# A change to a kernel

A Trainium2 kernel in Tile. Each change is traced through the code before it is run; then its result is given, and at the end why.

## The inputs

From the reference program:

~~~python
D_MODEL = 1024
BATCH = 1
SEQ = 256
DEPTH = 1
CONV_WIDTH = 512
CONV_KERNEL = 31
N_HEADS = 8
QK_NOPE_DIM = 64
QK_ROPE_DIM = 32
V_HEAD_DIM = 64
Q_LORA_RANK = 384
KV_LORA_RANK = 256
ROPE_THETA = 10000.0
Q_BLOCK = 128
QK_HEAD_DIM = QK_NOPE_DIM + QK_ROPE_DIM
MLA_WIDTH = N_HEADS * V_HEAD_DIM
D_FF = 2816
FFN_KERNEL = 3
N_BRANCHES = 2
NORM_EPS = 1e-6
IN_SPLITS = (2 * CONV_WIDTH, Q_LORA_RANK, KV_LORA_RANK, QK_ROPE_DIM, N_BRANCHES * D_MODEL)
D_IN = 2 * CONV_WIDTH + Q_LORA_RANK + KV_LORA_RANK + QK_ROPE_DIM + N_BRANCHES * D_MODEL
DEPTH_2 = 2
CHUNK = 64
RMS_EPS = 1e-6
POOL_WINDOWS = (2, 4, 8, 16)
N_POOL_GROUPS = len(POOL_WINDOWS)
POOL_WIDTH = D_MODEL // 2
POOL_GROUP = POOL_WIDTH // N_POOL_GROUPS
CONV_CH = D_MODEL // 2
CONV_K = 3
MIX_IN0 = POOL_WIDTH + 3 * CONV_CH
HEAD_DIM = 64
N_Q_HEADS = D_MODEL // HEAD_DIM
N_KV_HEADS = 2
Q_PER_KV = N_Q_HEADS // N_KV_HEADS
WINDOW = 128
WINDOW_CHUNKS = -(-WINDOW // CHUNK)
N_BUCKETS = 32
MAX_DISTANCE = 128
def setup_inputs(seed=0):
    out = dict(first_inputs(seed))
    for name, value in second_inputs(seed + 1).items():
        if name != "x":
            out[name + "_2"] = value
    return out
def setup_inputs(seed=0):
    import zlib
    import numpy as np
    out = dict(_drawn_inputs(seed))
    spreads = {}
    factors = {'conv_ln_b': 2.702,
     'q_norm_g': 8.0,
     'kv_norm_g': 3.246,
     'ev_norm_ffn_2': 3.09,
     'od_norm_mix_2': 3.952,
     'od_sinks_2': 64.0,
     'od_b_o_2': 10.242,
     'od_norm_ffn_2': 2.67,
     'final_norm_2': 23.222,
     'od_b_qkv_2': 3.76}
    for name, (base, spread) in spreads.items():
        noise = np.random.default_rng([zlib.crc32(name.encode()), seed]).standard_normal(out[name].shape)
        drawn = base * np.exp(spread * noise) if base else spread * noise
        out[name] = __import__('jax').numpy.asarray(drawn.astype(out[name].dtype))
    for name, factor in factors.items():
        out[name] = (out[name] * factor).astype(out[name].dtype)
    return out
~~~

## The kernel

This version passes the check below. Parts that the changes do not touch are left out, as marked.

~~~python
import math
from collections import deque
from contextlib import ExitStack
import numpy as np
import concourse.bass as bass
import concourse.bacc as bacc
import concourse.tile as tile
from concourse import mybir
from concourse.bass_utils import run_bass_kernel_spmd
F32 = mybir.dt.float32
F32R = mybir.dt.float32r
I32 = mybir.dt.int32
AF = mybir.ActivationFunctionType
ALU = mybir.AluOpType
AX = mybir.AxisListType
PSUM = bass.MemoryType.PSUM
T = 256
D = 1024
KD = 8
FF = 2816
KF = 22
FE = 3584
NE = 8
H1 = 8
EPS = 1e-6
BAND = 384
TWO_PI = 6.283185307179586
C1 = 6.28125
C2 = 0.0019350051879882812
C3 = TWO_PI - C1 - C2
NCAP = 128
WARM = (25, 8, 0)
N_MORE = 6
N_BRIEF = 20
N_LATE = 20
LEAD0 = 7
LEAD1 = 14
N_HALF = 5
N_LO = 3
WHOLE = 128
AHEAD = 3
NBG = 5
PG = 8
HASTE = 300
CONV_FIRST = 14
CONV_UQ = 2
BRIEF = {"late_sq", "late_y", "late_S", "late_St", "late_xe", "late_h", "late_ht", "late_o", "hl", "bias", "xqh", "xql", "K", "Q", "gate", "V", "P", "cy", "csq"}
PLAIN = {("conv_in", 0), ("conv_in", 1)} | {("gates", i) for i in range(PG)}
N_MM = 5
N_RAW = 6
N_PAIR = 24
def _tiles(w, cols, k0=0, kn=None):
    kt = w.shape[0] // 128
    kn = kt if kn is None else kn
    v = w.reshape(kt, 128, w.shape[1])[k0:k0 + kn][:, :, cols]
    return np.ascontiguousarray(v.transpose(1, 0, 2)).reshape(128, -1)
def _span(a, n):
    return np.arange(a, a + n)
def _perm_heads():
    return np.concatenate([np.concatenate([_span(64 * i, 64), _span(64 * (8 + i), 64)]) for i in range(8)])
def _dense_chunks():
    out = []
    def full(name, tag, k, starts, n=256):
        for s in starts:
            out.append((name, tag, _span(s, n), 0, k))
    for a in (0, 512, 256, 768):
        full("w_in", "conv_in", 8, [a])
    kr = 1664
    swap = np.concatenate([_span(kr + 16, 16), _span(kr, 16)])
    rope = np.concatenate([_span(kr - 64, 64), _span(kr, 32), swap])
    qkv = np.concatenate([_span(1024, 640), rope])
    for i in range(3):
        out.append(("w_in", "lat", qkv[256 * i:256 * i + 256], 0, 8))
    for half in range(2):
        cols = []
        for h in range(4 * half, 4 * half + 4):
            b = 96 * h
            cols += [_span(b, 96), _span(b + 80, 16), _span(b + 64, 16)]
        out.append(("w_uq", "uq", np.concatenate(cols), 0, 3))
    kn = np.concatenate([_span(128 * h, 64) for h in range(8)])
    vn = kn + 64
    out.append(("w_ukv", "ukv", np.concatenate([kn, vn]), 0, 2))
    full("w_in", "gates", 8, [1696 + 256 * i for i in range(8)])
    full("w_conv_out", "conv_out", 4, [0, 512], 512)
    full("w_mla_out", "mla_out", 4, [0, 512], 512)
    full("w_out", "out1", 8, [0, 256, 512, 768])
    for i in range(11):
        full("w_ffn_up", "ffn1", 8, [256 * i, FF + 256 * i])
    def down(name, tag):
        for c in range(4):
            for k0, kn in ((0, 8), (8, 8), (16, 6)):
                out.append((name, tag, _span(256 * c, 256), k0, kn))
    down("w_ffn_down", "down1")
    full("ev_w_in_2", "ev_in", 8, [0, 256, 1024, 1536, 1280, 1792, 512, 768])
    full("ev_w_out_2", "ev_out", 8, [0, 256, 512, 768])
    for i in range(11):
        full("ev_ffn_gate_2", "ffn2", 8, [256 * i])
        full("ev_ffn_up_2", "ffn2", 8, [256 * i])
    down("ev_ffn_down_2", "down2")
    out.append(("od_w_qkv_2", "kv", _span(1024, 256), 0, 8))
    q = _perm_heads()
    for i in range(4):
        out.append(("od_w_qkv_2", "q", q[256 * i:256 * i + 256], 0, 8))
    full("od_w_o_2", "od_out", 8, [0, 256, 512, 768])
    return out
CHUNKS = _dense_chunks()
SIZES = [len(c[2]) * c[4] for c in CHUNKS]
STARTS = np.concatenate([[0], np.cumsum(SIZES)]).astype(np.int64) * 128
_VECS = [
    ("norm1_g", 8), ("conv_dw_w", 124), ("conv_dw_b", 4), ("conv_ln_g", 4), ("conv_ln_b", 4),
    ("b_conv_out", 8), ("q_norm_g", 3), ("kv_norm_g", 2), ("norm2_g", 8), ("ffn_dw_w", 132),
    ("ffn_dw_b", 44), ("norm_f_g", 8), ("ev_norm_mix_2", 8), ("ev_pool_scale_2", 4),
    ("ev_conv_w_2", 12), ("ev_norm_ffn_2", 8), ("od_norm_mix_2", 8), ("b_q", 8), ("b_kv", 2),
    ("od_b_o_2", 8), ("od_norm_ffn_2", 8), ("od_router_2", 64), ("trig", 3), ("count", 64),
]
POFF = {}
NP = 0
for _n, _c in _VECS:
    POFF[_n] = (NP, _c)
    NP += _c
def _vec(a):
    a = np.asarray(a)
    a = a.reshape(-1, a.shape[-1])
    r, c = a.shape
    return np.ascontiguousarray(a.reshape(r, c // 128, 128).transpose(2, 1, 0)).reshape(128, -1)
def _trig_columns():
    inv = (1.0 / (np.float32(10000.0) ** (np.arange(0, 32, 2, dtype=np.float32) / np.float32(32)))).astype(np.float32)
    p = np.arange(128)
    freq = inv[p % 16]
    turn = np.where(p < 96, 0.25, np.where(p < 112, 0.5, 0.0)).astype(np.float32)
    phase = (turn.astype(np.float64) * TWO_PI).astype(np.float32)
    return np.stack([freq, turn, phase], 1).astype(np.float32)
def _counts():
    t = np.arange(16, dtype=np.float32) + 1
    rows = [np.float32(1.0) / np.minimum(t, np.float32(w)) for w in (2, 4, 8, 16)]
    return np.broadcast_to(np.concatenate(rows).astype(np.float32), (128, 64))
def _buckets():
    nb, ex = 16, 8
    rel = np.arange(BAND) - 255
    n = np.abs(rel)
    nf = np.maximum(n, 1).astype(np.float32)
    large = ex + (np.log(nf / np.float32(ex)) / np.float32(math.log(128 / ex)) * np.float32(nb - ex)).astype(np.int32)
    large = np.minimum(large, nb - 1)
    b = np.where(rel > 0, nb, 0) + np.where(n < ex, n, large)
    return (np.arange(32)[:, None] == b[None, :]).astype(np.float32)
def _at(j, part):
    if part == 4:
        return 6 * j + 8 if j < 6 else 40
    return part + (6 * j - 2 if j else 0)
def _square_consts():
    i = np.eye(128, dtype=np.float32)
    u = np.triu(np.ones((128, 128), np.float32), 1)
    j = np.broadcast_to(np.arange(1, 129, dtype=np.float32), (128, 128))
    return np.concatenate([i, u, j], 1)
# ... lines 155 to 190 left out
class Stream:
    def __init__(self, k, srcs, plain):
        self.k, self.srcs, self.plain, self.wide, self.lead = k, srcs, plain, None, LEAD0
        self.loaded = self.split = self.used = 0
        self.halves = [(i, q) for i, (_, n) in enumerate(srcs) for q in range(1 if i in plain else -(-n // 1024))]
        self.raw, self.parts = {}, {}
    def load(self, upto):
        nc = self.k.nc
        while self.loaded < min(upto, len(self.srcs)):
            i = self.loaded
            ap, n = self.srcs[i]
            more = self.wide is not None and (i - self.wide) % (N_RAW + N_MORE) < N_MORE
            t = (self.k.more if more else self.k.raw).tile([128, 2048], F32, name="raw")
            nc.sync.dma_start(t[:, :n], ap)
            self.raw[i] = t
            self.loaded += 1
    def halve(self):
# ... lines 208 to 210 left out
        self.load(i + 1)
        t, n = self.raw[i], self.srcs[i][1]
        if i in self.plain:
            self.parts[i] = [(t, None, n)]
# ... lines 215 to 217 left out
        if q == 0:
            self.hi = self.k.whi.tile([128, 2048], F32R, name="whi")
            self.lo = self.k.wlo.tile([128, 2048], F32R, name="wlo")
# ... lines 221 to 227 left out
    def next(self, kn):
        i = self.used
        self.load(i + self.lead)
        while self.split < len(self.halves) and (self.halves[self.split][0] <= i or self.ahead(i) < AHEAD):
            self.halve()
        self.used += 1
        cols = self.srcs[i][1] // kn
        out = []
        for hi, lo, n in self.parts.pop(i):
            out += [(hi[:, c:c + cols], lo if lo is None else lo[:, c:c + cols]) for c in range(0, n, cols)]
        return out
    def ahead(self, i):
        return sum(len(v) for j, v in self.parts.items() if j > i)
class Act:
    def __init__(self, tiles):
        self.p = tiles
    def __getitem__(self, i):
        return self.p[i // 2][:, i % 2]
class Body:
    def __init__(self, tc, ctx, aps, dbg=None, stop=None):
        self.tc, self.nc, self.ctx, self.a, self.dbg_aps, self.stop = tc, tc.nc, ctx, aps, dbg or {}, stop
        self.bg = deque()
    def dbg(self, name, act, n=128):
        if name in self.dbg_aps:
            for i, t in enumerate(act.p):
                t = t if t.dtype == F32 else t.bitcast(F32)
                self.nc.gpsimd.dma_start(self.dbg_aps[name][:n, 2 * i:2 * i + 2], t[:n])
    def par(self, name, i=0, n=1):
        s, _ = POFF[name]
        return self.vecs[:, s + i:s + i + n]
    def pair(self, name, dt=F32, shape=(128, 2, 256)):
        return (self.bp if name in BRIEF and self.bp else self.pp).tile(list(shape), dt, name=name, tag="pair")
    def act(self, name, n, dt=F32):
        return Act([self.pair(name, dt) for _ in range(n // 2)])
    def parts(self, name, n=8):
        return self.act(name + "h", n, F32R), self.act(name + "l", n, F32R)
    def row(self, name, shape=(128, 256), dt=F32):
        return self.rp.tile(list(shape), dt, name=name, tag="row")
    def small(self, name, n):
        return self.sm.tile([128, n], F32, name=name, tag=f"s{n}")
    def bank(self, shape=(128, 2, 256), name="mm", bufs=N_MM):
        return self.ps.tile(list(shape), F32, name=name, bufs=bufs)
    def aux(self, shape=(128, 2, 256)):
        return self.bank(shape, "aux", 8 - N_MM)
    def run_bg(self, n=1):
        for _ in range(n):
            while self.bg:
                g = self.bg[0]
                if next(g, "end") == "end":
                    self.bg.popleft()
                    continue
                self.bg.rotate(-1)
                break
    def drain_bg(self):
        while self.bg:
            self.run_bg()
    def mm(self, out, a, b, start, stop):
        self.nc.tensor.matmul(out, a, b, start=start, stop=stop, skip_group_check=True)
    def warm(self, n):
        if n:
            ps = self.aux((128, 128))
            for _ in range(n):
                self.mm(ps, self.ones, self.ones, True, True)
    def next(self, kn):
        self.w = self.st.next(kn)
    def mm3(self, ps, kn, nf, x, k0=0, first=True, last=True, c0=0):
        for k, (hi, lo) in enumerate(self.w):
            xh, xl = (None, None) if lo is None else (x[0][k0 + k], x[1][k0 + k])
            for f in range(nf):
                cs = slice(c0 + 128 * f, c0 + 128 * f + 128)
                if lo is None:
                    self.mm(ps[:, f], hi[:, cs], x[2][k0 + k], first and k == 0 and f == 0, last and k == kn - 1)
                    continue
                self.mm(ps[:, f], hi[:, cs], xh, first and k == 0 and f == 0, False)
                self.mm(ps[:, f], hi[:, cs], xl, False, False)
                self.mm(ps[:, f], lo[:, cs], xh, False, last and k == kn - 1)
    def dense(self, x, kn=8, c0=0, new=True, k0=0):
        if new:
            self.next(kn)
        ps = self.bank()
        self.mm3(ps, kn, 2, x, k0, c0=c0)
        return ps
    def halve(self, h, l, src, scale=None):
        nc = self.nc
        if scale is None:
            nc.scalar.activation(h, src, AF.Copy)
            nc.vector.tensor_sub(l, src, h.bitcast(F32))
        else:
            nc.scalar.activation(h, src, AF.Identity, scale=scale)
            nc.vector.scalar_tensor_tensor(l, src, scale, h.bitcast(F32), op0=ALU.mult, op1=ALU.subtract)
    def halve_scaled(self, dst, j, src, name):
        for f in range(2):
            self.halve(dst[0][2 * j + f], dst[1][2 * j + f], src[:, f], self.par(name, 2 * j + f))
    def stat(self):
        return {"acc": self.pair("acc"), "n": 0}
    def stat_add(self, s, v):
        nc = self.nc
        if s["n"] == 0:
            nc.scalar.activation(s["acc"], v, AF.Square)
        else:
            sq = self.pair("sq")
            nc.scalar.activation(sq, v, AF.Square)
            nc.vector.tensor_add(s["acc"], s["acc"], sq)
        s["n"] += 1
    def total(self, tiles):
        ps = self.aux()
        for i, t in enumerate(tiles):
            self.mm(ps[:, 0], self.ones, t, i == 0, i == len(tiles) - 1)
        return ps[:, 0]
    def sums(self, tiles):
        ps = self.aux((128, 2, 2))
        for b in range(2):
            for i, t in enumerate(tiles):
                self.mm(ps[:, b], t[:, 128 * b:128 * b + 128], self.ones[:, :2], i == 0, i == len(tiles) - 1)
        return ps[:, :, 0]
    def inv_rms(self, ps, n=D):
        r = self.small("r", 2)
        self.nc.scalar.activation(r, ps, AF.Sqrt, scale=1.0 / n, bias=self.eps)
        self.nc.vector.reciprocal(r, r)
        return r
    def spread(self, name, r, keep=True):
        nc = self.nc
        d, ps = self.row("diag"), self.aux()[:, 0]
        for b in range(2):
            ts = slice(128 * b, 128 * b + 128)
            nc.vector.tensor_scalar(d[:, ts], self.ident, r[:, b:b + 1], None, op0=ALU.mult)
            self.mm(ps[:, ts], self.ones, d[:, ts], True, True)
        if not keep:
            return ps
        t = self.row(name)
        nc.scalar.activation(t, ps, AF.Copy)
        return t
    def stat_rms(self, s):
        return self.spread("rstd", self.inv_rms(self.sums([s["acc"][:, 0], s["acc"][:, 1]])))
    def both(self, t):
        return t[:, None, :].to_broadcast([128, 2, 256])
    def body(self):
        tc, nc, ctx, a = self.tc, self.nc, self.ctx, self.a
        self.n_raw = N_RAW
        pool = lambda n, b, **kw: ctx.enter_context(tc.tile_pool(name=n, bufs=b, **kw))
        self.cp = pool("cp", 1)
        self.raw, self.whi, self.wlo = pool("rawp", self.n_raw), pool("whip", N_LO), pool("wlop", N_LO)
        self.sm, self.rp, self.pp = pool("sm", 8), pool("rp", 8), pool("pp", N_PAIR)
        self.brief = ExitStack()
        self.wp = self.brief.enter_context(tc.tile_pool(name="wp", bufs=1))
        self.bp = self.brief.enter_context(tc.tile_pool(name="bp", bufs=N_BRIEF))
        self.ps = pool("psp", 1, space=PSUM)
        self.dram = pool("dramp", 1, space=bass.MemoryType.DRAM)
        ctx.enter_context(tc.manual_schedule(engines={mybir.EngineType.SP}))
        wd, we = a["w_dense"], a["w_exp"]
        srcs = [(bass.AP(tensor=wd.tensor, offset=wd.offset + int(s), ap=[[z, 128], [1, z]]), z)
                for s, z in zip(STARTS, SIZES)]
        srcs += [(we[e, i], 2048) for e in range(NE) for i in range(42)]
        plain = {i for i, c in enumerate(CHUNKS) if (c[1], sum(d[1] == c[1] for d in CHUNKS[:i])) in PLAIN}
        self.st = Stream(self, srcs, plain)
        self.x = self.act("x", 8)
        self.vecs = self.cp.tile([128, NP], F32, name="vecs")
        nc.scalar.dma_start(self.vecs, a["vecs"])
        for i in range(4):
            nc.sync.dma_start(self.x.p[i], a["x_t"][:, 512 * i:512 * i + 512].rearrange("p (k t) -> p k t", t=T))
        self.sq = self.cp.tile([128, 384], F32, name="squares")
        nc.gpsimd.dma_start(self.sq, a["squares"])
        self.ident, self.upper, self.iota = (self.sq[:, 128 * i:128 * i + 128] for i in range(3))
        self.ones = self.cp.tile([128, 128], F32, name="ones")
        nc.vector.memset(self.ones, 1.0)
        self.eps = self.cp.tile([128, 1], F32, name="eps")
        nc.vector.memset(self.eps, EPS)
        self.st.load(3)
        self.identr = self.cp.tile([128, 128], F32R, name="identr")
        self.warm(WARM[0])
        self.first_norm()
        for f in (self.block1, self.ffn1, self.even, self.ffn2, self.odd, self.moe):
            f()
            if self.stop == f.__name__:
                return
    def first_norm(self):
        nc = self.nc
        s = self.stat()
        xg, xf = self.act("xg", 8), self.act("xf", 8)
        for f in range(8):
            nc.scalar.activation(xg[f], self.x[f], AF.Identity, scale=self.par("norm1_g", f))
        for p in self.x.p:
            self.stat_add(s, p)
        self.xg = None, None, xg
        self.rstd = self.stat_rms(s)
        h, l = self.parts("xn")
        for i in range(4):
            nc.vector.tensor_mul(xf.p[i], xg.p[i], self.both(self.rstd))
            self.halve(h.p[i], l.p[i], xf.p[i])
        self.xn = h, l, xf
        nc.vector.tensor_copy(self.identr, self.ident)
        self.trig()
    def trig(self):
        nc = self.nc
        pi = self.row("posi", dt=I32)
        nc.gpsimd.dma_start(pi, self.a["pos"].partition_broadcast(128).rearrange("p a t -> p (a t)"))
        self.tg = self.row("trig")
        ang, n = self.tg, self.row("turns")
        nc.vector.tensor_copy(n, pi)
        nc.vector.tensor_scalar(ang, n, self.par("trig", 0), None, op0=ALU.mult)
        nc.vector.tensor_scalar(n, ang, 1.0 / TWO_PI, self.par("trig", 1), op0=ALU.mult, op1=ALU.add)
        nc.vector.tensor_scalar(n, n, 12582912.0, None, op0=ALU.add)
        nc.vector.tensor_scalar(n, n, -12582912.0, None, op0=ALU.add)
        for c in (C1, C2, C3):
            nc.vector.scalar_tensor_tensor(ang, n, -c, ang, op0=ALU.mult, op1=ALU.add)
        nc.vector.tensor_scalar(ang, ang, self.par("trig", 2), None, op0=ALU.add)
        nc.vector.tensor_scalar(ang, ang, -3.1415925, 3.1415925, op0=ALU.max, op1=ALU.min)
        nc.scalar.activation(ang, ang, AF.Sin)
    def block1(self):
        nc = self.nc
        u = self.wp.tile([128, 4, 286], F32, name="wide")
        self.wide = u
        nc.gpsimd.memset(u[:, :, :15], 0.0)
        nc.gpsimd.memset(u[:, :, 271:], 0.0)
        for i in range(2):
            x = self.xn if i else self.xg
            val, gate, z = self.dense(x), self.dense(x), self.pair("z")
            y = u[:, 2 * i:2 * i + 2, 15:271]
            if i == 0:
                nc.vector.tensor_mul(y, val, self.both(self.rstd))
                nc.vector.tensor_mul(z, gate, self.both(self.rstd))
                val, gate = y, z
            gated = nc.scalar.activation(z, gate, AF.Sigmoid)
            nc.vector.tensor_mul(y, val, z)
        with self.tc.issue_after(gated.ins):
            nc.scalar.activation(self.small("warm", 1), self.eps, AF.Sqrt)
        conv = self.conv31(u)
        step = lambda n: [next(conv) for _ in range(n)]
        lat, lp, sq = self.act("lat", 6), self.parts("lat", 6), self.act("lsq", 6)
        kr, t = self.pair("kr"), self.pair("krt")
        def latent(name, a, b):
            r = self.spread("lr", self.inv_rms(self.sums([sq[k] for k in range(a, b)]), 128 * (b - a)), False)
            for k in range(a, b):
                nc.vector.scalar_tensor_tensor(lat[k], lat[k], self.par(name + "_norm_g", k - a), r,
                                               op0=ALU.mult, op1=ALU.mult)
                self.halve(lp[0][k], lp[1][k], lat[k])
        for i in range(2):
            nc.scalar.activation(lat.p[i], self.dense(self.xn), AF.Copy)
            nc.scalar.activation(sq.p[i], lat.p[i], AF.Square)
        latent("q", 0, 3)
        p = self.dense(self.xn)
        nc.scalar.activation(lat[4], p[:, 0], AF.Copy)
        nc.scalar.activation(sq[4], lat[4], AF.Square)
        nc.vector.tensor_mul(t[64:96, 0], p[64:96, 1], self.tg[64:96])
        nc.vector.tensor_mul(t[64:96, 1], p[96:, 1], self.tg[96:])
        latent("kv", 3, 5)
        self.K, self.Q = self.act("K", 8), self.act("Q", 8)
        for r in (slice(64, 96), slice(96, 128)):
            nc.vector.tensor_add(kr[r, 1], t[64:96, 0], t[64:96, 1])
        for k in self.K.p:
            nc.scalar.activation(k[64:], kr[64:, 1:2].to_broadcast([64, 2, 256]), AF.Copy)
        gates = self.act("gate", 16)
        self.gate_i = 0
        def gate():
            p = self.dense(self.xn)
            nc.scalar.activation(gates.p[self.gate_i], p, AF.Copy)
            self.gate_i += 1
            self.run_bg(NBG)
# ... lines 486 to 499 left out
        V = []
# ... lines 501 to 517 left out
        for _ in range(8):
            gate()
        self.drain_bg()
        self.dbg("ch", self.conv[0])
# ... lines 522 to 539 left out
        self.dbg("x1", self.x)
    def project(self, y, gname, bias=None):
        s, xn = self.stat(), self.parts("xn")
        for j in range(4):
            self.residual(j, self.dense(y), s, xn, gname, bias)
        self.rstd, self.xn = self.stat_rms(s), xn
    def residual(self, j, ps, s, xn, gname, bias=None):
        nc = self.nc
        x = self.x.p[j]
        if bias is None:
            nc.vector.tensor_add(x, ps, x)
        else:
            for f in range(2):
                nc.vector.scalar_tensor_tensor(x[:, f], ps[:, f], self.par(bias, 2 * j + f), x[:, f],
                                               op0=ALU.add, op1=ALU.add)
        self.stat_add(s, x)
        if xn is not None:
            self.halve_scaled(xn, j, x, gname)
    def conv31(self, u):
        nc = self.nc
        y = self.act("cy", 4)
        n = 0
        for c in range(4):
# ... lines 563 to 572 left out
        for p in y.p:
            nc.vector.tensor_sub(p, p, self.both(mu))
        sq = self.act("csq", 4)
        for p, q in zip(y.p, sq.p):
            nc.scalar.activation(q, p, AF.Square)
# ... lines 578 to 583 left out
        for c in range(4):
            nc.scalar.activation(y[c], y[c], AF.Silu, scale=self.par("conv_ln_g", c), bias=self.par("conv_ln_b", c))
        yield
        for i in range(2):
            self.halve(self.conv[0].p[i], self.conv[1].p[i], y.p[i])
    def mla(self, V, o):
        nc = self.nc
        scale = 96.0 ** -0.5
        P, PT, R = {}, {}, {}
        po = None
        def scores(h):
# ... lines 595 to 601 left out
            for q in range(2):
                self.last_exp = nc.scalar.activation(p[:, q], ps[:, q], AF.Exp, bias=mx[:, q:q + 1], scale=scale,
                                                     accum_out=mx[:, 2 + q:3 + q])
            if h % 2 == 0:
# ... lines 606 to 608 left out
        def turn(h):
            ps = self.aux()
            for k in range(2):
                for q in range(2):
                    nc.tensor.transpose(ps[:, k, 128 * q:128 * q + 128], P[h][:, q, 128 * k:128 * k + 128], self.ident)
            t = self.pair("PT")
            nc.scalar.activation(t, ps, AF.Copy)
            PT[h] = t
# ... lines 617 to 634 left out
    def out_bank(self):
        ps = self.aux((128, 512))
        return ps[:, :256].rearrange("p (b h c) -> p b h c", b=2, h=2), ps[:, 256:]
    def turn_out(self, o, i, po, turned, r):
        nc = self.nc
        t = self.row("oq")
        nc.vector.tensor_tensor(t.rearrange("p (a c) -> p a c", c=64), po.rearrange("p b h c -> p (b h) c"),
                                r[:, :, None].to_broadcast([128, 4, 64]), op=ALU.mult)
        for b in range(2):
            nc.tensor.transpose(turned[:, 128 * b:128 * b + 128], t[:, 128 * b:128 * b + 128], self.ident)
        self.halve(o[0][i], o[1][i], turned)
    def ffn_mul(self, g, u):
        h, l = self.pair("hh", F32R), self.pair("hl", F32R)
        self.nc.vector.tensor_mul(g, g, u)
        self.halve(h, l, g)
        self.hid[0].p.append(h)
        self.hid[1].p.append(l)
    def down(self, done):
        for j in range(4):
            ps = self.bank()
            for k0, kn in ((0, 8), (8, 8), (16, 6)):
                self.next(kn)
                self.mm3(ps, kn, 2, self.hid, k0, k0 == 0, k0 == 16)
            done(j, ps)
    def ffn1(self):
# ... lines 660 to 662 left out
        for i in range(11):
            ys = []
            for part in range(2):
# ... lines 666 to 668 left out
                for f in range(2):
                    t = 22 * part + 2 * i + f
                    w = lambda j: self.par("ffn_dw_w", 3 * t + j)
                    nc.scalar.activation(y[:, f], z[:, f], AF.Identity, scale=w(1), bias=self.par("ffn_dw_b", t))
                    nc.vector.scalar_tensor_tensor(y[:, f, 1:], z[:, f, :255], w(0), y[:, f, 1:],
                                                   op0=ALU.mult, op1=ALU.add)
# ... lines 675 to 682 left out
        def done(j, ps):
            self.residual(j, ps, s, None, None)
            for f in (2 * j, 2 * j + 1):
                nc.scalar.activation(x2[f], self.x[f], AF.Identity, scale=self.par("norm_f_g", f))
            self.halve_scaled(xn, j, x2.p[j], "ev_norm_mix_2")
            self.stat_add(s2, x2.p[j])
# ... lines 689 to 701 left out
    def even(self):
# ... lines 703 to 708 left out
        ping = [self.wp.tile([128, 272], F32, name=f"ping{i}") for i in range(2)]
# ... lines 710 to 712 left out
        for i in range(2):
            p = self.dense(self.xn)
            nc.vector.tensor_mul(u[:, 2 * i:2 * i + 2, 16:272], p, rb)
        def pool():
            for g in range(4):
                ug = u[:, g, :272]
                for n in range(g + 1):
                    src, d = (ping[(n + 1) % 2] if n else ug), ping[n % 2]
                    nc.vector.tensor_add(d[:, 16:], src[:, 16:], src[:, 16 - (1 << n):272 - (1 << n)])
                yield
                t = self.row("pl")
                nc.vector.scalar_tensor_tensor(t, d[:, 16:], 0.5 ** (g + 1), ug[:, 16:],
                                               op0=ALU.mult, op1=ALU.subtract)
                nc.vector.tensor_mul(t[:, :16], d[:, 16:32], self.par("count", 16 * g, 16))
                nc.vector.tensor_sub(t[:, :16], t[:, :16], ug[:, 16:32])
                yield
                ps = self.aux()
                self.mm(ps[:, 0], pw[:, g], t, True, True)
                self.halve(y[0][g], y[1][g], ps[:, 0], self.par("ev_pool_scale_2", g))
                yield
        self.bg.append(pool())
        self.bias_table()
        cs = []
        for i in range(2):
            z, t, c = self.pair("z"), self.pair("t"), self.pair("c")
            nc.vector.tensor_mul(z, self.dense(self.xn), rb)
            self.run_bg(2)
            nc.vector.tensor_mul(t, self.dense(self.xn), rb)
            nc.vector.tensor_mul(z, z, t)
            for f in range(2):
                w = lambda j: self.par("ev_conv_w_2", 3 * (2 * i + f) + j)
                nc.scalar.activation(c[:, f], z[:, f], AF.Identity, scale=w(2))
                nc.vector.scalar_tensor_tensor(c[:, f, 1:], z[:, f, :255], w(1), c[:, f, 1:], op0=ALU.mult, op1=ALU.add)
                nc.vector.scalar_tensor_tensor(c[:, f, 2:], z[:, f, :254], w(0), c[:, f, 2:], op0=ALU.mult, op1=ALU.add)
            cs.append(c)
            self.run_bg(2)
        for i in range(2):
            t = self.pair("t")
            nc.vector.tensor_mul(t, self.dense(self.xn), rb)
            nc.vector.tensor_mul(t, t, cs[i])
            self.halve(y[0].p[2 + i], y[1].p[2 + i], t)
            self.run_bg(2)
        self.drain_bg()
        self.dbg("yh", y[0])
        self.project(y, "ev_norm_ffn_2")
        self.dbg("x3", self.x)
    def ffn2(self):
        nc = self.nc
        rb = self.both(self.rstd)
        self.hid = Act([]), Act([])
        for i in range(11):
            g, u = self.pair("y"), self.pair("z")
            nc.vector.tensor_mul(g, self.dense(self.xn), rb)
            nc.scalar.activation(g, g, AF.Silu)
            nc.vector.tensor_mul(u, self.dense(self.xn), rb)
            self.ffn_mul(g, u)
        s, xn = self.stat(), self.parts("xq")
        self.bias_load()
        self.down(lambda j, ps: self.residual(j, ps, s, xn, "od_norm_mix_2"))
        self.rstd, self.xn = self.stat_rms(s), xn
        self.dbg("x4", self.x)
    def bias_table(self):
        nc = self.nc
        oh, rb = self.pair("buckets", shape=(32, BAND)), self.row("relb", (32, 16))
        nc.gpsimd.dma_start(oh, self.a["buckets"])
        nc.gpsimd.dma_start(rb, self.a["rel_bias"])
        ps = self.aux((128, BAND))
        self.mm(ps[:16], rb, oh, True, True)
        t = self.pair("band", shape=(16, BAND))
        nc.scalar.activation(t, ps[:16], AF.Copy)
        self.skew = self.dram.tile([16, 128 * BAND], F32, name="skew")
        nc.gpsimd.dma_start(self.skew.rearrange("h (q r) -> h q r", q=128),
                            t[:, None, :].to_broadcast([16, 128, BAND]))
    def bias_load(self):
        nc = self.nc
        self.bias = Act([self.pair("bias") for _ in range(8)])
        for i, t in enumerate(self.bias.p):
            src = bass.AP(tensor=self.skew.tensor, offset=self.skew.offset + 2 * i * 128 * BAND + 127,
                          ap=[[BAND - 1, 128], [128 * BAND, 2], [1, 256]])
            nc.gpsimd.dma_start(t, src)
            nc.gpsimd.memset(t[:64, :, 192:], -1e30)
            nc.gpsimd.memset(t[64:, :, :64], -1e30)
    def odd(self):
        nc = self.nc
        rb = self.both(self.rstd)
        self.sinks = self.small("sinks", 16)
        nc.gpsimd.dma_start(self.sinks, self.a["sinks"].partition_broadcast(128).rearrange("p a t -> p (a t)"))
        gw = self.pair("gw", shape=(128, 8, 8))
        nc.vector.tensor_mul(gw, self.par("od_router_2", 0, 64).rearrange("p (k e) -> p k e", e=NE),
                             self.par("od_norm_ffn_2", 0, 8)[:, :, None].to_broadcast([128, 8, 8]))
        kv, z = self.pair("kv"), self.pair("z")
        nc.vector.tensor_mul(z, self.dense(self.xn), rb)
        for f in range(2):
            nc.scalar.activation(kv[:, f], z[:, f], AF.Identity, bias=self.par("b_kv", f))
        ps = self.aux((128, 2, 128))
        for b in range(2):
            nc.tensor.transpose(ps[:, b], kv[:, 1, 128 * b:128 * b + 128], self.ident)
        V = self.row("V2", (128, 2, 128))
        nc.scalar.activation(V, ps, AF.Copy)
        o = self.parts("o")
        stages = [self.attend(i, kv, V, o) for i in range(8)]
        self.Q = Act([])
        live = []
        def step():
            for g in live[::-1]:
                if next(g, "end") == "end":
                    live.remove(g)
        for j in range(4):
            p, z, q = self.dense(self.xn), self.pair("z"), self.pair("q")
            nc.vector.tensor_mul(z, p, rb)
            for f in range(2):
                nc.scalar.activation(q[:, f], z[:, f], AF.Identity, bias=self.par("b_q", 2 * j + f))
            self.Q.p.append(q)
            for i in (2 * j, 2 * j + 1):
                live.append(stages[i])
                step()
        while live:
            step()
        self.brief.close()
        self.bp = None
        self.brief = ExitStack()
        self.more = self.brief.enter_context(self.tc.tile_pool(name="more", bufs=N_MORE, reuse_waits="tile"))
        self.st.wide, self.st.lead = self.st.loaded, LEAD1
        s = self.stat()
        self.x0 = [[self.pair("x0", shape=(128, 512)) for _ in range(2)] for _ in range(2)]
        self.xt = [[self.pair("xt", shape=(128, 512)) for _ in range(2)] for _ in range(2)]
        self.low = self.cp.tile([128, NE, NE], F32, name="low")
        nc.vector.tensor_tensor(self.low, self.iota[:, None, :NE].to_broadcast([128, NE, NE]),
                                self.iota[:, :NE, None].to_broadcast([128, NE, NE]), op=ALU.is_lt)
        lg = self.aux((128, 2, 8))
        self.ex = {}
        for j in range(4):
            ps = self.dense(o)
            with self.tc.high_priority(offset=HASTE):
                x = self.x.p[j]
                for f in range(2):
                    nc.vector.scalar_tensor_tensor(x[:, f], ps[:, f], self.par("od_b_o_2", 2 * j + f), x[:, f],
                                                   op0=ALU.add, op1=ALU.add)
                for f in range(2):
                    for b in range(2):
                        self.mm(lg[:, b], x[:, f, 128 * b:128 * b + 128], gw[:, 2 * j + f], j + f + b == 0, j + f == 4)
                ps = self.aux()
                for f in range(2):
                    for b in range(2):
                        nc.tensor.transpose(ps[:, b, 128 * f:128 * f + 128], x[:, f, 128 * b:128 * b + 128], self.ident)
                if j == 3:
                    place = self.rank(lg)
                cs = slice(256 * (j % 2), 256 * (j % 2) + 256)
                for b in range(2):
                    nc.scalar.activation(self.x0[b][j // 2][:, cs], ps[:, b], AF.Copy)
                if j == 3:
                    place()
                    S = self.slots(0)
                    xe = self.feats(0, S)
        for x in self.x.p:
            self.stat_add(s, x)
        self.dbg("x5", self.x)
        self.weigh(s)
        self.weights(0, S, xe)
    def attend(self, i, kv, V, o):
        nc = self.nc
        s1, s0 = self.pair("s1"), self.row("s0", (128, 2, 128))
        for g in range(2):
            h, r = 8 * g + i, slice(64 * g, 64 * g + 64)
            ps = self.aux((128, BAND))
            self.mm(ps[:, :256], self.Q[i][r, 128:], kv[r, 0], True, True)
            self.mm(ps[:, 256:], self.Q[i][r, :128], kv[r, 0, :128], True, True)
            nc.vector.scalar_tensor_tensor(s1[:, g], ps[:, :256], 0.125, self.bias[h], op0=ALU.mult, op1=ALU.add)
            nc.vector.scalar_tensor_tensor(s0[:, g], ps[:, 256:], 0.125, self.bias[h][:, 128:], op0=ALU.mult, op1=ALU.add)
        m = self.small("m", 16)
        mx, nm, sm, se = (m[:, 4 * n:4 * n + 4].rearrange("p (b g) -> p b g", b=2) for n in range(4))
        sink = self.sinks[:, None, i::8].to_broadcast([128, 2, 2])
        nc.vector.tensor_reduce(mx[:, 0], s0, axis=AX.X, op=ALU.max)
        nc.vector.tensor_reduce(mx[:, 1], s1, axis=AX.X, op=ALU.max)
        nc.vector.tensor_tensor(mx, mx, sink, op=ALU.max)
        nc.vector.tensor_scalar(nm, mx, -1.0, None, op0=ALU.mult)
        nc.vector.tensor_tensor(se, sink, mx, op=ALU.subtract)
        for b, s in ((0, s0), (1, s1)):
            for g in range(2):
                nc.scalar.activation(s[:, g], s[:, g], AF.Exp, bias=nm[:, b, g:g + 1], accum_out=sm[:, b, g:g + 1])
        nc.scalar.activation(se, se, AF.Exp)
        nc.vector.tensor_add(sm, sm, se)
        nc.vector.reciprocal(sm, sm)
        yield
        pt = []
        for g in range(2):
            ps = self.aux((128, BAND))
            for n, t in enumerate((s0[:, g], s1[:, g, :128], s1[:, g, 128:])):
                nc.tensor.transpose(ps[:, 128 * n:128 * n + 128], t, self.ident)
            pt.append(self.pair("pt", shape=(128, BAND)))
            nc.scalar.activation(pt[g], ps, AF.Copy)
        yield
        po, turned = self.out_bank()
        for g in range(2):
            r = slice(64 * g, 64 * g + 64)
            self.mm(po[:, 0, g], pt[g][:, :128], V[:, 0, r], True, True)
            self.mm(po[:, 1, g], pt[g][:, 128:256], V[:, 0, r], True, False)
            self.mm(po[:, 1, g], pt[g][:, 256:], V[:, 1, r], False, True)
        self.turn_out(o, i, po, turned, m[:, 8:12])
    def rank(self, lg):
        nc = self.nc
        sm = lambda n: self.cp.tile([128, 2, NE], F32, name=n)
        l, sel, rank = self.logits, self.sel, self.ranks = sm("l"), sm("sel"), sm("rank")
        c = self.row("c", (128, 2, NE, 2 * NE))
        mine = l[:, :, :, None].to_broadcast([128, 2, NE, NE])
        other = l[:, :, None, :].to_broadcast([128, 2, NE, NE])
        nc.vector.tensor_copy(l, lg)
        nc.vector.tensor_tensor(c[:, :, :, NE:], other, mine, op=ALU.is_equal)
        nc.vector.tensor_tensor(c[:, :, :, :NE], other, mine, op=ALU.is_gt)
        nc.vector.tensor_mul(c[:, :, :, NE:], c[:, :, :, NE:], self.low[:, None].to_broadcast([128, 2, NE, NE]))
        nc.vector.tensor_reduce(rank, c, axis=AX.X, op=ALU.add)
        nc.vector.tensor_scalar(sel, rank, 2.0, None, op0=ALU.is_lt)
        self.warm(WARM[1])
        pc = self.aux((128, 3, NE))
        self.mm(pc[:, 0], self.upper, sel[:, 0], True, True)
        self.mm(pc[:, 1], self.upper, sel[:, 1], True, False)
        self.mm(pc[:, 1], self.ones, sel[:, 0], False, True)
        self.warm(WARM[2])
        self.place = sm("place")
        def place():
            nc.vector.scalar_tensor_tensor(self.place, pc[:, :2], 1.0, sel, op0=ALU.add, op1=ALU.mult)
        return place
    def weigh(self, s):
        nc = self.nc
        oh1, oh2, t = (self.cp.tile([128, 2, NE], F32, name=n) for n in ("oh1", "oh2", "ohl"))
        m = self.cp.tile([128, 5, 2], F32, name="tops")
# ... lines 939 to 947 left out
        rs = self.small("rs", 2)
        nc.scalar.activation(rs, ps[:, :, 0], AF.Sqrt, scale=1.0 / D, bias=self.eps)
        nc.vector.reciprocal(rs, rs)
        w1, w2 = m[:, 3], m[:, 4]
# ... lines 952 to 957 left out
        self.scal = self.cp.tile([128, 2, NE, 2], F32, name="scal")
# ... lines 959 to 962 left out
    def slots(self, e):
        S = self.row("S", (128, 2, NCAP))
        for b in range(2):
            self.nc.vector.tensor_scalar(S[:, b], self.iota, self.place[:, b, e:e + 1], None, op0=ALU.is_equal)
        return S
    def weights(self, e, S, xe):
        nc = self.nc
        S_t = self.row("St", (128, T), F32R)
        ps = self.aux((128, 258))
        for b in range(2):
            self.mm(ps[:, 256:], S[:, b], self.scal[:, b, e], b == 0, b == 1)
        for b in range(2):
            nc.tensor.transpose(ps[:, 128 * b:128 * b + 128], S[:, b], self.ident)
        cs = self.small("cs", 2)
        nc.vector.tensor_copy(cs, ps[:, 256:])
        nc.scalar.activation(S_t, ps[:, :256], AF.Copy)
        self.ex[e] = {"St": S_t, "cw": cs[:, 0:1], "rs": cs[:, 1:2], "x": xe}
    def feats(self, e, S):
        xe = [[self.pair("xe" + n, F32R, (128, 4, NCAP)) for _ in range(2)] for n in "hl"]
        for i in range(4):
            ps = self.aux((128, 2, NCAP))
            h, ks = i // 2, (2 * i % 4, 2 * i % 4 + 1)
            for k in ks:
                for b in range(2):
                    self.mm(ps[:, k % 2], self.x0[b][h][:, 128 * k:128 * k + 128], S[:, b], b == 0, b == 1)
            for k in ks:
                self.halve(xe[0][h][:, k], xe[1][h][:, k], ps[:, k % 2], self.par("od_norm_ffn_2", 4 * h + k))
        return xe
    def gather(self, e):
        S = self.slots(e)
        yield
        xe = self.feats(e, S)
        yield
        self.weights(e, S, xe)
    def wide_mm(self, ps, x):
        for h in range(2):
            self.next(4)
            for k, (hi, lo) in enumerate(self.w):
                xh, xl = x[0][h][:, k], x[1][h][:, k]
                self.mm(ps, xh, hi, h + k == 0, False)
                self.mm(ps, xl, hi, False, False)
                self.mm(ps, xh, lo, False, h + k == 4)
    def expert(self, e, before, after=None):
# ... lines 1006 to 1008 left out
        def hidden(g, u):
            h = self.pair("h", shape=(128, 512))
            self.last_silu = nc.scalar.activation(h, g, AF.Silu, scale=x["rs"])
            nc.vector.scalar_tensor_tensor(h, u, x["rs"], h, op0=ALU.mult, op1=ALU.mult)
            return h
        def turn(h):
            ps = self.aux((128, 4, NCAP))
            for k in range(4):
                nc.tensor.transpose(ps[:, k], h[:, 128 * k:128 * k + 128], self.ident)
            t = [self.pair("ht" + n, F32R, (128, 4, NCAP)) for n in "hl"]
            self.halve(t[0], t[1], ps)
            return t
        def down(j, t):
            for c in range(2):
                self.next(4)
                for f, (hi, lo) in enumerate(self.w):
                    hh, hl = t[0][:, f], t[1][:, f]
                    self.mm(out[c], hh, hi, j + f == 0, False)
                    self.mm(out[c], hl, hi, False, False)
                    self.mm(out[c], hh, lo, False, j == 6 and f == 3)
                if j == 6:
                    o.append([self.pair("o" + n, F32R, (128, 512)) for n in "hl"])
                    self.halve(o[c][0], o[c][1], out[c], x["cw"])
                    if after:
# ... lines 1033 to 1050 left out
    def scatter(self, S_t, o, first, cols=(0, 1)):
        for c in cols:
            for b in range(2):
                ps = self.aux((128, 512))
                st = S_t[:, 128 * b:128 * b + 128]
                self.mm(ps, st, o[c][0], True, False)
                self.mm(ps, st, o[c][1], False, True)
                self.nc.vector.tensor_add(self.xt[b][c], ps, (self.x0 if first else self.xt)[b][c])
    def count(self):
        nc = self.nc
        pc = self.aux((128, NE))
        for b in range(2):
            self.mm(pc, self.ones, self.sel[:, b], b == 0, b == 1)
        most, top = self.small("most", 1), self.cp.tile([128, 1], I32, name="topi")
        nc.vector.tensor_reduce(most, pc, axis=AX.X, op=ALU.max)
        nc.vector.tensor_copy(top, most)
        self.late = self.cp.tile([128, 2, NE], F32, name="late")
        nc.vector.tensor_scalar(self.late, self.place, -float(NCAP), None, op0=ALU.add)
        self.most = nc.values_load(top[0:1, 0:1], min_val=0, max_val=T,
                                   skip_runtime_bounds_check_because="a count of tokens")
    def overflow(self):
        self.brief.close()
        self.bp = self.ctx.enter_context(self.tc.tile_pool(name="late", bufs=N_LATE, reuse_waits="tile"))
        with self.tc.If(self.most > NCAP):
            last = None
            for e in range(NE):
                last = self.late_expert(e, last)
            end = {}, self.small("ss", 4)
            for c in range(2):
                self.square(*end, c)
            self.finish(*end)
    def late_expert(self, e, last):
        nc = self.nc
        we = self.a["w_exp"]
        def chunk(i, k):
            t = self.raw.tile([128, 2048], F32, name="raw")
            nc.sync.dma_start(t, we[e, i])
            return t.rearrange("p (k c) -> p k c", k=k)
        S, S_t = self.pair("late_S", shape=(128, 2, NCAP)), self.pair("late_St", shape=(128, T))
        with self.tc.issue_after(last.ins) if last else ExitStack():
            for b in range(2):
# ... lines 1092 to 1101 left out
        for h in range(2):
            ps = self.aux((128, 4, NCAP))
            xe.append(self.pair("late_xe", shape=(128, 4, NCAP)))
            for k in range(4):
                for b in range(2):
# ... lines 1107 to 1109 left out
        for j in range(7):
            gu = []
            for part in range(2):
# ... lines 1113 to 1117 left out
                gu.append(ps)
            t = self.pair("late_h", shape=(128, 512))
            nc.scalar.activation(t, gu[0], AF.Silu, scale=cs[:, 1:2])
            nc.vector.scalar_tensor_tensor(t, gu[1], cs[:, 1:2], t, op0=ALU.mult, op1=ALU.mult)
            ps = self.aux((128, 4, NCAP))
            for k in range(4):
                nc.tensor.transpose(ps[:, k], t[:, 128 * k:128 * k + 128], self.ident)
            ht = self.pair("late_ht", shape=(128, 4, NCAP))
            nc.scalar.activation(ht, ps, AF.Copy)
            for c in range(2):
# ... lines 1128 to 1130 left out
        for c in range(2):
            o = self.pair("late_o", shape=(128, 512))
            nc.scalar.activation(o, out[c], AF.Copy, scale=cs[:, 0:1])
            for b in range(2):
# ... lines 1135 to 1145 left out
        def after(out, c):
            self.scatter(*out, (c,))
            self.square(*end, c)
# ... lines 1149 to 1160 left out
    def square(self, y, ss, c):
        nc = self.nc
        for b in range(2):
            sq = self.pair("late_sq", shape=(128, 512))
            nc.scalar.activation(sq, self.xt[b][c], AF.Square, accum_out=ss[:, 2 * b + c:2 * b + c + 1])
            if c == 0:
                y[b] = self.pair("late_y", shape=(128, 512))
                nc.vector.tensor_mul(y[b], self.xt[b][c], self.fin[c])
    def finish(self, y, ss):
# ... lines 1170 to 1172 left out
        nc.vector.tensor_add(r, v[:, :, 0], v[:, :, 1])
        nc.scalar.activation(r, r, AF.Sqrt, scale=1.0 / D, bias=self.eps)
        nc.vector.reciprocal(r, r)
        out = lambda b, c: self.a["out"][0, 128 * b:128 * b + 128, 512 * c:512 * c + 512]
        for b in range(2):
            nc.scalar.activation(y[b], y[b], AF.Copy, scale=r[:, b:b + 1])
            nc.scalar.dma_start(out(b, 0), y[b])
            t = self.pair("late_y", shape=(128, 512))
            nc.vector.scalar_tensor_tensor(t, self.xt[b][1], r[:, b:b + 1], self.fin[1], op0=ALU.mult, op1=ALU.mult)
            nc.sync.dma_start(out(b, 1), t)
def _program(tc, aps, dbg=None, stop=None):
    with ExitStack() as ctx:
        Body(tc, ctx, aps, dbg, stop).body()
def kernel(**inputs):
    arrays = _layout(inputs)
    nc = bacc.Bacc("TRN2", target_bir_lowering=False, num_devices=1)
    aps = {n: nc.dram_tensor(n, v.shape, mybir.dt.from_np(v.dtype), kind="ExternalInput").ap()
           for n, v in arrays.items()}
    aps["out"] = nc.dram_tensor("out", (1, T, D), F32, kind="ExternalOutput").ap()
    with tile.TileContext(nc) as tc:
        _program(tc, aps)
    r = run_bass_kernel_spmd(nc, [arrays], core_ids=[0])
    return r.results[0]["out"]
~~~

## The check

Each version is built for the chip and then run in the instruction-level simulator with its race detector on. The run must end, and the outputs must be finite and agree with the reference within bounds. A version can fail by a data race, a semaphore race, a deadlock, NaN or inf, wrong values, a read of memory that it has not written, or a refusal by the build. The simulator fills memory that was never written with NaN and refuses most reads of bytes that still belong to an earlier tile. Tile gives a tile its slot at its first write; tiles of one tag take their slots in the order in which the code first writes them, while other ready work may be reordered; a deadlock over slots is found when the kernel is built. The race detector takes semaphore waits and drains, with what follows from them, as order. Queue order serves between TensorE's matmuls and transposes, except in the row-tile case below; on another engine it does not order a compute instruction's write after an earlier compute instruction's read, whatever the distance. It also counts as data races, when nothing orders them, two engines on one PSUM bank and 32-partition quadrant, reads included; two matmuls from different row tiles of one tiling mode into one bank and quadrant; and two Pool instructions in which different Q7 cores both read or both write the same 16 partitions, the cores being counted from each operand's start partition. A wait on an engine's compute instruction covers its earlier compute instructions. Most reads of SBUF or PSUM bytes last written under another tensor's name are refused, padding included.

## Change 1, to the kernel above

~~~diff
--- before.py
+++ after.py
@@ -30,11 +30,11 @@
 C3 = TWO_PI - C1 - C2
 NCAP = 128
 WARM = (25, 8, 0)
-N_MORE = 6
-N_BRIEF = 20
+N_MORE = 7
+N_BRIEF = 24
 N_LATE = 20
-LEAD0 = 7
-LEAD1 = 14
+LEAD0 = 8
+LEAD1 = 13
 N_HALF = 5
 N_LO = 3
 WHOLE = 128
@@ -48,7 +48,7 @@
 PLAIN = {("conv_in", 0), ("conv_in", 1)} | {("gates", i) for i in range(PG)}
 N_MM = 5
 N_RAW = 6
-N_PAIR = 24
+N_PAIR = 20
 def _tiles(w, cols, k0=0, kn=None):
     kt = w.shape[0] // 128
     kn = kt if kn is None else kn
~~~

### Trace

1. The diff, in order.
 - `N_MORE` 6→7: slots of pool "more" (8 KiB raw tiles), and the modulus in `load`.
 - `N_BRIEF` 20→24: slots of pool "bp", tag "pair".
 - `LEAD0` 7→8 and `LEAD1` 14→13: how far `load` runs ahead of `next`.
 - `N_PAIR` 24→20: slots of pool "pp", tag "pair", 2 KiB each.

2. `N_MORE`, space. Before `odd` closes `brief`, pp+bp was 24·2+20·2 = 88 KiB and is now 20·2+24·2 = 88 KiB. Afterwards pp+more was 48+48 = 96 KiB and is now 40+56 = 96 KiB. In the late phase pp+late falls from 48+40 to 40+40 KiB. All other pools are untouched, so no peak grows and space is settled.

3. `N_MORE`, indices. `(i - self.wide) % (N_RAW + N_MORE) < N_MORE` now sends 7 of every 13 loads to `more` and 6 to `raw`. That matches 7 and 6 slots.

4. Leads. `LEAD0` = 8 over 6 raw slots asks the SP queue for loads up to i+7. Those past the sixth wait for a release by earlier chunks, in order. `LEAD1` = 13 equals 6+7 slots. A load writes only its own tile, so no data question arises here.

5. `N_BRIEF` grows a pool under the same tag, so fewer waits arise there.

6. `N_PAIR`, first norm. `pair` sends a name to bp only if it is in `BRIEF`; "x", "xg", "xf", "xnh", "xnl", "acc", "sq", "z", "lat", "lath", "latl", "lsq" are not there, so all use pp. First writes: x 4, xg 4, then acc and rotating sq, then xf, h, l four times. acc is last read by `sums` in `stat_rms`, before `self.rstd` exists, so acc and sq are free when xf and xn fill. The peak is 4+4+4+8 = 20. It fits exactly.

7. `block1`, i = 0: `z` is a 21st tile. Does it block? Its first write, `nc.vector.tensor_mul(z, gate, self.both(self.rstd))`, follows both dense products on `self.xg`, the last readers of xg. Four slots come back, and z proceeds. After i = 1, z is released by `nc.vector.tensor_mul(y, val, z)`.

8. What lives on: x 4 (residuals), xn h and l 8 (`dense(self.xn)` for lat and gates), and xf 4. xf is `self.xn[2]`, read by `x[2][k0 + k]` when `lo is None`; `PLAIN` holds ("gates", 0..7), so the eight `gate()` calls read it. They are traced after the latents. That is 16 live and 4 free (8 free before the change).

9. The latents. For i = 0, 1, `nc.scalar.activation(lat.p[i], ...)` and `nc.scalar.activation(sq.p[i], ...)` first write lat0, lsq0, lat1, lsq1: now 20 live, none free.
 `latent("q", 0, 3)` sums `sq[0]`, `sq[1]`, `sq[2]`. lsq0 is then dead; lsq1 is not, because `sq[3]` is summed by `latent("kv", 3, 5)`.
 For k = 0, `halve` writes `lp[0][0]` with `nc.scalar.activation(h, src, AF.Copy)`: lath0 takes lsq0's slot. Then `nc.vector.tensor_sub(l, src, h.bitcast(F32))` first writes latl0, a 21st tile.

10. Can any of the 20 come free first?
 - lat0: that very subtraction reads `lat[0]`, and k = 1 reads `lat[1]`, whose low half goes into latl0. No.
 - lat1: `lat[2]` (k = 2) is halved into lath1 and latl1, later first writes of the tag; `lat[3]` is for kv. No.
 - lsq1: kv's sums also need `sq[4]`, computed from lat2, first written after latl0. No.
 - lath0: the subtraction reads it. No.
 - x: last needed by residual work after the latents. No.
 - xn and xf: all eight gates must finish.

11. Could the scheduler run the gates early and free xf? The third lat product takes a "mm" bank whose evacuation writes lat[4], in lat2, behind latl0 in tag order. By `CHUNKS`, "uq" (384 rows, the q latent) and "ukv" (the kv latent) are consumed from the stream before "gates". The kv latent has no halves without lath1 and lat2, also behind latl0. The lines that call uq and ukv are left out, but `_dense_chunks` fixes that order, and the visible gates loop stands after `V = []`. The gates therefore come behind work that waits for latl0, and the cycle closes.

12. Cross-check with 24 slots: the 8 free ones take lat0, lsq0, lat1, lsq1, lath0, latl0, lath1, latl1 exactly; lat0 and lsq0 then free for lat2 and lsq2. This agrees with the passing constant.

13. Weighing: space, stream indices and the brief pool close. The pp pool lacks one slot at the first `tensor_sub` of the q latent, on the main path and whatever the input. The forecast is a slot deadlock found while the kernel is built, ahead of any simulated value.

Verdict before the run: it deadlocks (chance of passing: 4 in 100).

### Result

The version deadlocked.

~~~text
DeadlockException: Deadlock detected!
Tile y_2869 (needed by I-2871, InstActivation from kernel.py::672) is waiting for a slot of tag 'pair' of pool 'pp' (bufs=20); all of that tag's slots are held by hh_2049, hh_2187, hh_2325, hh_2463, hh_2601, hh_2739, x_89, x_90, x_91, x_92, xnh_1634, xnh_1635, xnh_1636, xnh_1637, xnl_1638, xnl_1639, xnl_1640, xnl_1641, y_2802, z_2868.
Tile mm_3233 (needed by I-3234, InstMatmult from kernel.py::285) is waiting for a slot of tag 'mm' (without tag= or offset=, a tile's tag is its name) of pool 'psp' (bufs=5); all of that tag's slots are held by mm_2890, mm_2957, mm_3028, mm_3095, mm_3166.
Tile whi_3300 (needed by I-3302, InstActivation from kernel.py::221) is waiting for a slot of tag 'whi' (without tag= or offset=, a tile's tag is its name) of pool 'whip' (bufs=3); all of that tag's slots are held by whi_3091, whi_3162, whi_3229.
Tile raw_3363 (needed by I-3364, InstDMACopy from kernel.py::204) is waiting for a slot of tag 'raw' (without tag= or offset=, a tile's tag is its name) of pool 'rawp' (bufs=6); all of that tag's slots are held by raw_2949, raw_3020, raw_3087, raw_3158, raw_3225, raw_3296.
If the tiles on a line above must be live at the same time, raise bufs= for their tag or give some of them another tag.
  line 1192, in kernel: with tile.TileContext(nc) as tc:
~~~

## Trying a fix

The message's first line stops an activation in `ffn1`, not the q latent of trace steps 9 to 11. Pool `pp` has all 20 slots held: six `hh`, four `x`, four `xnh`, four `xnl`, `y_2802` and `z_2868`; `y_2869` is the twenty-first. The `mm`, `whi` and `raw` lines are queues backed up behind it. Each round keeps one more `hh` until `down`, while `xn` serves every round. Round 9 needs 9+12+3 = 24, so `N_PAIR = 20` set this off. With `N_PAIR = 20` kept, this repair takes four tiles out of `pp` throughout these rounds. The four slots added by `N_BRIEF = 24` suit `xnl`, whose uses end before `brief` closes. Restoring `N_PAIR` instead would add 8 KiB to both peaks of step 2.

~~~diff
--- before.py
+++ after.py
@@ -45,5 +45,5 @@
 CONV_FIRST = 14
 CONV_UQ = 2
-BRIEF = {"late_sq", "late_y", "late_S", "late_St", "late_xe", "late_h", "late_ht", "late_o", "hl", "bias", "xqh", "xql", "K", "Q", "gate", "V", "P", "cy", "csq"}
+BRIEF = {"late_sq", "late_y", "late_S", "late_St", "late_xe", "late_h", "late_ht", "late_o", "hl", "bias", "xqh", "xql", "xnl", "K", "Q", "gate", "V", "P", "cy", "csq"}
 PLAIN = {("conv_in", 0), ("conv_in", 1)} | {("gates", i) for i in range(PG)}
 N_MM = 5
~~~

Without `xnl`, round 9 of `ffn1` needs 9+8+3 = 20 slots of `pp`. In round 10 the last product frees `xnh` before the second `y`. In `bp`, four `xnl` leave the 20 slots the passing version had. The pools keep their sizes. The main risk is the expert phase, where `x0`, `xt`, two sets of `xe`, `h` and `ht` share 20 slots instead of 24 and part of the order is left out; that makes a second deadlock possible. Chance of passing: 66 in 100.

The patched version passed the check.

The run confirms that moving `xnl` to `bp` cures the deadlock for the check, and that the expert phase builds on 20 `pp` slots; the patched version was not run on a chip. Every constant of the change stays. While `xnl` is live, the four slots added to `bp` are spent on it. The order of the second `y` in round 10 rested on left-out lines 666 to 668.

## Why change 1 failed

By the check's terms, a first write waits until a slot of its tag in its pool is free, and a tile with a reader still to come releases nothing. In `ffn1` the kept set grows with each trip, so `bufs` must cover the late trips, not the first. With 24 slots, the last trips were covered; at 20, only trips up to i = 5 fit.

On a chip. The build stops while the instructions are being ordered, so no program exists and nothing reaches a chip.

The trace in hindsight. The outcome was reached by a wrong cause: the build passed the latents and stopped in `ffn1`, which no step traced.

Step 8 is false at "xn h and l 8 (`dense(self.xn)` for lat and gates)". All eight gates are in `PLAIN`, so they read only `x[2]`, xf. The third lat product is the last reader of h and l. It needs its weight halves and a mm bank but no slot of pp, so it can run early and release eight slots.

Step 10 is therefore false at "xn and xf: all eight gates must finish"; this holds for xf alone. Step 11's "the cycle closes" and step 13's "lacks one slot at the first `tensor_sub`" fall with it. Step 12 is false at "exactly": by step 9, `lath0` takes the slot of `lsq0`, so at most seven slots are needed for those eight tiles. The fit at 24 confirmed nothing. Step 11 also leaned on left-out uq and ukv calls.

To carry over. When a pool's `bufs` is cut, count its live tiles in every phase, above all in loops that append a kept tile per trip such as `hh`. Find each tile's true last reader through the operand branch taken, here `x[2]` for plain chunks.
